# A change to a kernel

A Trainium2 kernel in raw Bass. Each change is traced through the code before it is run; then its result is given, and at the end why.

## The inputs

From the reference program:

~~~python
D_MODEL = 1024
BATCH = 1
SEQ = 1024
DEPTH = 1
CONV_CH = D_MODEL // 2
CONV_WIDTH = 31
N_HEADS = 8
HEAD_DIM = 64
ATTN_WIDTH = N_HEADS * HEAD_DIM
D_FF = ((8 * D_MODEL // 3 + 255) // 256) * 256
Q_BLOCK = 128
EPS = 1e-6
COL_SIZES = (2 * CONV_CH,
             ATTN_WIDTH,
             ATTN_WIDTH,
             ATTN_WIDTH,
             N_HEADS,
             D_MODEL,
             D_MODEL)
IN_COLS = sum(COL_SIZES)
COL_SPLITS = tuple(int(s) for s in np.cumsum(COL_SIZES)[:-1])
CTX_LEN = 256
GRID_W = 64
ATTN_HEADS = 4
ATTN_HEAD_DIM = 64
ATTN_V_DIM = 2 * ATTN_HEAD_DIM
ATTN_QK_W = ATTN_HEADS * 2 * ATTN_HEAD_DIM
ATTN_V_W = ATTN_HEADS * ATTN_V_DIM
CONV_W = 512
CONV_K = 3
MIX_W = ATTN_V_W + CONV_W
PROJ_W = 2 * ATTN_QK_W + ATTN_V_W + 3 * CONV_W
ROPE_BASE = 10000.0
ROT_AXIS = ATTN_HEAD_DIM // 2
N_EXPERTS = 16
CAP_FACTOR = 2
D_EXPERT = 1024
_drawn_inputs = setup_inputs
def setup_inputs(seed=0):
    out = dict(first_inputs(seed))
    for name, value in second_inputs(seed + 1).items():
        if name != "x":
            out[name + "_2"] = value
    return out
def setup_inputs(seed=0):
    import zlib
    import numpy as np
    out = dict(_drawn_inputs(seed))
    spreads = {}
    factors = {'g_conv_ln': 3.253,
     'b_conv_ln': 3.644,
     'g_q': 5.788,
     'g_k': 4.73,
     'norm_post_ffn_2': 4.774,
     'lambda_q1_2': 3.608,
     'lambda_q2_2': 8.0,
     'lambda_k2_2': 8.0,
     'subln_g_2': 5.965}
    for name, (base, spread) in spreads.items():
        noise = np.random.default_rng([zlib.crc32(name.encode()), seed]).standard_normal(out[name].shape)
        drawn = base * np.exp(spread * noise) if base else spread * noise
        out[name] = __import__('jax').numpy.asarray(drawn.astype(out[name].dtype))
    for name, factor in factors.items():
        out[name] = (out[name] * factor).astype(out[name].dtype)
    return out
~~~

## The kernel

This version passes the check below. Parts that the changes do not touch are left out, as marked.

~~~python
from contextlib import ExitStack
import numpy as np
import concourse.bass as bass
from concourse import mybir
ALU = mybir.AluOpType
ACT = mybir.ActivationFunctionType
F32 = mybir.dt.float32
F32R = mybir.dt.float32r
U32 = mybir.dt.uint32
AX = mybir.AxisListType
P = 128
S = 1024
D = 1024
NT = S // P
EPS = 1e-6
# ... lines 16 to 19 left out
CTX = 256
# ... lines 21 to 23 left out
class Queue:
    def __init__(self, engine, sem):
        self.engine, self.sem, self.count, self.seen = engine, sem, 0, {}
    def wait(self, *tickets):
        for t in tickets:
            if t is None:
                continue
            if isinstance(t, list):
                self.wait(*t)
                continue
            sem, value = t
            if self.seen.get(sem.name, 0) < value:
                self.seen[sem.name] = value
                self.engine.wait_ge(sem, value)
    def do(self, fn):
        self.count += 1
        fn(self.engine).then_inc(self.sem, 1)
        return self.sem, self.count
    def run(self, fn):
        fn(self.engine)
class Landing:
    def __init__(self, sem):
        self.sem, self.count = sem, 0
    def dma(self, queue, out, in_):
        self.count += 16
        queue.engine.dma_start(out, in_).then_inc(self.sem, 16)
        return self.sem, self.count
# ... lines 51 to 54 left out
def _program(nc, ctx, a, out):
    sem = lambda n: ctx.enter_context(nc.semaphore(n))
# ... lines 57 to 62 left out
    ps = ctx.enter_context(nc.psum_tensor("ps", [P, 8, 512], F32))
    dram = lambda n, *shape: nc.dram_tensor(n, shape, F32, kind="Internal").ap()
    xh_dram, ff_dram, x3_dram, mod_dram = (dram("xhat_scratch", S, D), dram("ff_scratch", S, D),
                                           dram("x3_scratch", S, D), dram("mod_scratch", 4, 6 * D))
    landings = {}
    def land(name):
        if name not in landings:
            landings[name] = Landing(sem("d_" + name))
        return landings[name]
# ... lines 72 to 83 left out
    reg = lambda kb, *shape: view(F32, kb, shape)
    regR = lambda kb, *shape: view(F32R, kb, shape)
    pair = lambda hi, lo, *shape: (regR(hi, *shape), regR(lo, *shape))
    mpos = [0]
    def m(*shape):
        n = int(np.prod(shape))
        v = misc[:, mpos[0]:mpos[0] + n]
        mpos[0] += n
        assert mpos[0] <= MISC, mpos
        if len(shape) == 2:
            v = v.rearrange("p (a b) -> p a b", a=shape[0])
        return v
    pe_now = lambda: (pe.sem, pe.count)
    everyone = lambda: [(q.sem, q.count) for q in (pe, dve, act, pool) if q.count]
    bfree = [None] * 8
    bnext = [0]
    def bank():
        b = bnext[0] % 8
        bnext[0] += 1
        pe.wait(bfree[b])
        return b
    def mm(o, l, r, start, stop, last):
        fn = lambda e: e.matmul(o, l, r, start=start, stop=stop, skip_group_check=True)
        return pe.do(fn) if last else pe.run(fn)
    def mm3(o, l, r, start, stop, last):
        mm(o, l[0], r[0], start, False, False)
        mm(o, l[0], r[1], False, False, False)
        return mm(o, l[1], r[0], False, stop, last)
    at = lambda p, *idx: (p[0][idx], p[1][idx])
    def tr(o, i, ident_, last):
        fn = lambda e: e.transpose(o, i, ident_)
        return pe.do(fn) if last else pe.run(fn)
    def split(src, dst, waits, free=None):
        hi, lo = dst
        act.wait(*waits)
        act.wait(free)
        t = act.do(lambda e: e.activation(hi, src, ACT.Copy))
        dve.wait(*waits)
        dve.wait(t, free)
        return dve.do(lambda e: e.tensor_tensor(lo, src, hi.bitcast(F32), ALU.subtract))
    def split_psum(src, dst, scale, waits, free=None):
        hi, lo = dst
        act.wait(*waits)
        act.wait(free)
# ... lines 128 to 132 left out
        dve.wait(t, free)
# ... lines 134 to 138 left out
    class Stream:
# ... lines 140 to 144 left out
        def add(self, *specs):
            self.specs += specs
        def load(self):
            while self.loaded < len(self.specs) and self.loaded < self.made + len(self.raw):
                i, r = self.loaded, self.loaded % len(self.raw)
                self.loaded += 1
                sp.wait(self.raw_free[r])
                off = 0
                for c, n, src in self.specs[i]:
                    v = reg(self.raw[r], self.size)[:, off:off + c * n]
                    self.landed[i] = land(f"{self.name}{r}").dma(sp, v.rearrange("p (c n) -> p c n", c=c), src)
                    off += c * n
                assert off <= self.size
# ... lines 158 to 163 left out
        def make(self, ahead):
            self.load()
            while (self.made < len(self.specs) and self.made <= self.used + ahead
# ... lines 167 to 170 left out
                dst = tuple(x[:, 0:n] for x in self.slot(p_))
# ... lines 172 to 177 left out
        def get(self, ahead=2):
            self.make(ahead)
            i = self.used
            self.used += 1
            assert i in self.ready
            pe.wait(self.ready[i])
            out_, off = [], 0
            for c, n, _ in self.specs[i]:
                out_.append(tuple(x[:, off:off + c * n].rearrange("p (c n) -> p c n", c=c)
                                  for x in self.slot(i % len(self.parts))))
                off += c * n
            return i % len(self.parts), out_
        def done(self, slot, ticket, ahead=1):
            self.part_free[slot] = ticket
    ident = m(P)
# ... lines 193 to 195 left out
    nhalf = m(64)
# ... lines 197 to 212 left out
    ws = Stream([153, 157, 161], [169, 177, 185], 1024, "w")
    for mt in range(4):
# ... lines 215 to 224 left out
    L = land("rows")
# ... lines 226 to 241 left out
    L = land("small")
# ... lines 243 to 262 left out
    bfree[b] = t
# ... lines 264 to 268 left out
    col = lambda name, i: colsA[:, where[name] + i:where[name] + i + 1]
# ... lines 270 to 283 left out
    def turned(scratch, dst, i0, i1, gains, biases, temps, t_xh, dst_free, gain_t=None):
        done = []
# ... lines 286 to 306 left out
    for i in range(8):
        act.wait(xa_t[i], t_ss[i - 2] if i > 1 else None)
        t_ss.append(act.do(lambda e: e.activation(reg(96 + 4 * (i % 2), D), xa(i), ACT.Square,
                                                  accum_out=ss[:, i:i + 1])))
    HT_done = []
    for i0 in (0, 4):
# ... lines 313 to 319 left out
    for mt in range(4):
        c = CA[:, mt, :]
        s, (wg,) = ws.get()
        for hf in range(2):
            pe.wait(HT_done[hf])
            h_ = slice(hf * 512, (hf + 1) * 512)
# ... lines 326 to 333 left out
        for hf in range(2):
            h_ = slice(hf * 512, (hf + 1) * 512)
# ... lines 336 to 339 left out
            t2 = dve.do(lambda e: e.tensor_tensor(c[:, h_], ps[:, b, :], c[:, h_], ALU.mult))
# ... lines 341 to 344 left out
    def conv_steps(n):
        for _ in range(n):
# ... lines 347 to 350 left out
            tap, ct = k // 4, k % 4
# ... lines 352 to 357 left out
            else:
                dve.wait(conv["t"][ct])
# ... lines 360 to 375 left out
    bfree[b] = t
# ... lines 377 to 395 left out
    SQ = [reg(86.0625 + 1 * j, 256) for j in range(2)]
    OM = [reg(88.0625, P), m(P)]
    PB = [reg(89 + 4 * j, 1024) for j in range(2)]
    PT = [reg(97 + 4 * j, 8, P) for j in range(2)]
# ... lines 400 to 427 left out
        bfree[b] = t_cc
        pool.wait(t_cc)
    def project(g):
# ... lines 431 to 435 left out
        for i in range(NT):
# ... lines 437 to 455 left out
            t2 = dve.do(lambda e: e.tensor_reduce(st4[j], SQ[j].rearrange("p (h d) -> p h d", h=4), AX.X, ALU.add))
            sq_rd[j] = t2
            dve.wait(t2)
            t2 = dve.do(lambda e: e.tensor_scalar(st4[j], st4[j], 1.0 / 64, EPS, ALU.mult, ALU.add))
            pool.wait(t2)
# ... lines 461 to 487 left out
        bfree[b] = ta
        return [ta, tv]
    def attention(g, ready):
        units = [(i, h) for i in range(NT) for h in range(2)]
        st = {}
        def qk(u):
            i, h = units[u]
            kw = (i + 1) * P
            b0 = 0 if u % 2 == 0 else 2
            pe.wait(bfree[b0], bfree[b0 + 1])
# ... lines 498 to 505 left out
            sv = ps[:, b0:b0 + 2, :].rearrange("p a b -> p (a b)")[:, 0:kw]
# ... lines 507 to 509 left out
            t2 = act.do(lambda e: e.activation(PB[j][:, 0:kw], sv, ACT.Exp, bias=nmax[j], accum_out=rsum[j]))
            bfree[b0] = bfree[b0 + 1] = t2
            st[u] = t2
        def turn_p(u):
            i, h = units[u]
            j = u % 2
            pe.wait(st[u])
            ts = []
            for c0 in range(0, i + 1, 4):
# ... lines 519 to 525 left out
                o, i_ = PT[j][:, c0:c0 + n, :].rearrange("p a b -> p (a b)"), ps[:, b, 0:n * P]
# ... lines 527 to 530 left out
            dve.wait(st[u])
            st[("r", u)] = dve.do(lambda e: e.reciprocal(rinv[j], rsum[j]))
            st[u] = (st[u], ts)
        def pv(u):
            i, h = units[u]
            j = u % 2
            te, ts = st[u]
            pe.wait(*ts)
# ... lines 539 to 542 left out
            dve.wait(t, st[("r", u)], om_free[i % 2])
# ... lines 544 to 547 left out
        def turn_o(i):
            pe.wait(st[("o", i)], bfree[7])
# ... lines 550 to 575 left out
    for mt in range(8):
        ws.add([(8, P, w_in[:, :, 2568 + mt * P:2568 + (mt + 1) * P])])
    for mt in range(8):
        cs = slice(mt * P, (mt + 1) * P)
# ... lines 580 to 583 left out
    for mt in range(8):
        s, (w,) = ws.get()
        for hf in range(2):
            h_ = slice(hf * 512, (hf + 1) * 512)
# ... lines 588 to 615 left out
    CN = (lambda ct: view(F32R, 100 if ct == 0 else 193 + 4 * (ct - 1) if ct < 3 else 165, [1024]),
# ... lines 617 to 620 left out
    for hf in range(2):
        b = bank()
        pe.wait(mean[hf])
        for ct in range(4):
# ... lines 625 to 627 left out
        t1 = dve.do(lambda e: e.tensor_scalar(r, ps[:, b, :], 1.0 / 512, EPS, ALU.mult, ALU.add))
        bfree[b] = t1
        act.wait(t1)
        t1 = act.do(lambda e: e.activation(r, r, ACT.Sqrt))
        dve.wait(t1)
        t1 = dve.do(lambda e: e.reciprocal(r, r))
        dve.wait(t1)
        for ct in range(4):
# ... lines 636 to 642 left out
    for ct, hf, v, tm in t_cn:
        act.wait(tm)
        t = act.do(lambda e: e.activation(v, v, ACT.Silu, bias=col("b_conv_ln", ct), scale=col("g_conv_ln", ct)))
        h_ = slice(hf * 512, (hf + 1) * 512)
# ... lines 647 to 651 left out
    for mt in range(8):
        s0, (wb_,) = ws.get()
        gbs = []
        for hf in range(2):
            h_ = slice(hf * 512, (hf + 1) * 512)
# ... lines 657 to 665 left out
        for hf in range(2):
            h_ = slice(hf * 512, (hf + 1) * 512)
            b2, b3 = bank(), bank()
            pe.wait(*CN_done, *OS_done)
            for k in range(4):
                t2 = mm3(ps[:, b2, :], at(wc_, slice(None), k), (CN[0](k)[:, h_], CN[1](k)[:, h_]), k == 0, k == 3,
# ... lines 672 to 676 left out
            dve.wait(t2, *GA_done)
# ... lines 678 to 688 left out
    X = reg(105, 8, 1024)
# ... lines 690 to 698 left out
    def residual(q, i, b, waits, square):
        qs = slice(q * 256, (q + 1) * 256)
        dve.wait(*waits)
        bfree[b] = dve.do(lambda e: e.tensor_tensor(X[:, i, qs], ps[:, b, 0:256], X[:, i, qs], ALU.add))
        if square:
            act.wait(bfree[b], jk_t[i % 2])
            jk_t[i % 2] = act.do(lambda e: e.activation(jk[i % 2], X[:, i, qs], ACT.Square,
                                                        accum_out=ss4[:, i, q:q + 1]))
# ... lines 707 to 726 left out
    def norm_start(scratch, free):
        out_ = []
        for i0 in (0, 4):
# ... lines 730 to 733 left out
            dve.wait(free)
            out_.append(xhat(lambda i: X[:, i, :], scratch, i0, i0 + 4, t_inv))
        return out_
# ... lines 737 to 741 left out
    for fs in groups:
        for f in fs:
            ws.add([(8, P, wfi[:, :, f * P:(f + 1) * P])], [(8, P, wfi[:, :, FF + f * P:FF + (f + 1) * P])])
            for _ in range(2 if f in (20, 21) else 1):
# ... lines 746 to 748 left out
        for q in range(4):
            qs = slice(q * 256, (q + 1) * 256)
            f0, f1 = fs[0], fs[-1] + 1
            ws.add([(3, 256, wfo[:, f0:f0 + 3, qs])], [(f1 - f0 - 3, 256, wfo[:, f0 + 3:f1, qs])])
    assert nada == 24
    ws.load()
    H2 = pair(0, 32, 8, 1024)
    scr = lambda i: reg(64 + 4 * i, D)
    t_xh = norm_start(scr, None)
    H2_free = pe_now()
    H2_done = [turned(scr, H2, i0, i0 + 4, lambda f: col("g_ffn", f), None, None, t_xh[i0 // 4], H2_free)
               for i0 in (0, 4)]
    scr_last = pe_now()
# ... lines 762 to 768 left out
    def ada():
        n_ = an[0]
        an[0] += 1
        j = n_ % 2
        s0, (w0,) = ws.get()
        s1, (w1,) = ws.get(1)
        b = bank()
        pe.wait(t_cv)
        for k in range(8):
            w = at(w0, slice(None), k) if k < 4 else at(w1, slice(None), k - 4)
            mm(ps[0:4, b, 0:256], cv[:, k, 0:4], w[0], k == 0, False, False)
            t = mm(ps[0:2, b, 0:256], cv[:, k, 0:2], w[1], False, k == 7, k == 7)
        ws.done(s0, t)
        ws.done(s1, t)
        dve.wait(t, arow_free[j])
        t = dve.do(lambda e: e.tensor_copy(arow[j][0:4, :], ps[0:4, b, 0:256]))
        bfree[b] = t
        pool.wait(t)
        arow_free[j] = land(f"mod{j}").dma(pool, mod_dram[:, n_ * 256:(n_ + 1) * 256], arow[j][0:4, :])
        mod_t[:] = (mod_t + [arow_free[j]])[-2:]
    for gi, fs in enumerate(groups):
        A = [pair(slots6[j], slots6[j] + 4, 1024) for j in range(len(fs))]
        a_free = pe_now()
        A_done = []
        for fi, f in enumerate(fs):
            s0, (wg,) = ws.get()
            vs = []
            for hf in range(2):
                pe.wait(H2_done[hf])
                h_ = slice(hf * 512, (hf + 1) * 512)
                v = ft[nt_[0] % 4]
                nt_[0] += 1
                b = bank()
                for k in range(8):
                    t = mm3(ps[:, b, :], at(wg, slice(None), k), at(H2, slice(None), k, h_), k == 0, k == 7, k == 7)
# ... lines 804 to 806 left out
                vs.append((v, t1, h_))
            ws.done(s0, t)
            s1, (wu,) = ws.get()
            for v, t1, h_ in vs:
                b = bank()
                for k in range(8):
                    t = mm3(ps[:, b, :], at(wu, slice(None), k), at(H2, slice(None), k, h_), k == 0, k == 7, k == 7)
                dve.wait(t1, t)
                t2 = dve.do(lambda e: e.tensor_tensor(v[0], ps[:, b, :], v[0], ALU.mult))
                bfree[b] = t2
                v[1] = split(v[0], (A[fi][0][:, h_], A[fi][1][:, h_]), [t2], a_free)
                A_done.append(v[1])
            ws.done(s1, t)
            for _ in range(2 if f in (20, 21) else 1):
                ada()
        last = gi == len(groups) - 1
        nf = len(fs)
        for q in range(4):
            s0, (w0,) = ws.get()
            s1, (w1,) = ws.get(1)
            pe.wait(*A_done)
            for i in range(NT):
                b = bank()
                for f in range(nf):
                    w = at(w0, slice(None), f) if f < 3 else at(w1, slice(None), f - 3)
                    t = mm3(ps[:, b, 0:256], (A[f][0][:, i * P:(i + 1) * P], A[f][1][:, i * P:(i + 1) * P]), w,
                            f == 0, f == nf - 1, f == nf - 1)
                if i == NT - 1:
                    ws.done(s0, t)
                    ws.done(s1, t)
                X_t[i] = residual(q, i, b, [t, X_t[i] if gi == 0 and q == 0 else None], last)
                if i == NT - 1:
                    ws.make(0)
    ffn_last = pe_now()
    w2 = a["w_in_2"][0].rearrange("(c p) n -> p c n", p=P)
    kspec = lambda mt: [(8, P, w2[:, :, 512 + mt * P:512 + (mt + 1) * P])]
# ... lines 843 to 853 stand in the diff
    mg, mgc, mg2 = m(8), m(8), m(8)
    pool.wait(*mod_t, ffn_last)
    lm = land("mrow")
    for r, (hi, lo) in enumerate(((0, 2), (1, 3))):
        for part, row in ((mrow[0], hi), (mrow[1], lo)):
            for n_, (d0, c0) in enumerate(((0, 0), (16, 3))[:2 - r]):
                src = mod_dram[row:row + 1, c0 * D:(c0 + 2) * D].rearrange("o (c p) -> (o c) p", p=P)
                lm.dma(pool, part[32 * r + d0:32 * r + d0 + 16, :], src)
    for d0, c0 in ((0, 0), (16, 3), (32, 0)):
        t = lm.dma(pool, mrow[2][d0:d0 + 16, :],
                   a["b_ada_2"][:, c0 * D:(c0 + 2) * D].rearrange("o (c p) -> (o c) p", p=P))
    dve.wait(t)
    t = dve.do(lambda e: e.tensor_tensor(mrow[0][0:48, :], mrow[0][0:48, :], mrow[1][0:48, :], ALU.add))
    dve.wait(t)
    t = dve.do(lambda e: e.tensor_tensor(mrow[0][0:48, :], mrow[0][0:48, :], mrow[2][0:48, :], ALU.add))
    pe.wait(t)
    b = bank()
    t = tr(ps[:, b, 0:48], mrow[0][0:48, :], ident[0:48, 0:48], True)
    dve.wait(t)
    t = dve.do(lambda e: e.tensor_copy(modT, ps[:, b, 0:48]))
    bfree[b] = t
    dve.wait(t)
    def gain(dst, name, c0):
        g0 = colsA[:, where[name]:where[name] + 8]
        return dve.do(lambda e: e.scalar_tensor_tensor(out=dst, in0=modT[:, c0:c0 + 8], scalar=1.0, in1=g0,
                                                       op0=ALU.add, op1=ALU.mult))
    gain(mg, "norm_pre_mix_2", 8)
    gain(mgc, "norm_pre_mix_2", 40)
    t_mg = gain(mg2, "norm_pre_ffn_2", 24)
    shift = lambda c0, f: modT[:, c0 + f:c0 + f + 1]
    iC = [m(1), m(1)]
    xc = [reg(96 + 4 * j, D) for j in range(2)]
    cin = a["ctx_2"].rearrange("o s d -> (o s) d")
    XC = pair(137, 145, 8, CTX)
    t_scC = []
    for j in range(2):
        tx = land(f"xc{j}").dma(pool, xc[j], cin[j * P:(j + 1) * P, :])
        act.wait(tx, ffn_last)
        t = act.do(lambda e: e.activation(reg(193 + 4 * j, D), xc[j], ACT.Square, accum_out=iC[j]))
        dve.wait(t)
        t = dve.do(lambda e: e.tensor_scalar(iC[j], iC[j], 1.0 / D, EPS, ALU.mult, ALU.add))
        pool.wait(t)
        t = pool.do(lambda e: e.tensor_tensor(iC[j], iC[j], nhalf[:, 0:1], ALU.pow))
        dve.wait(t)
        t_scC.append(dve.do(lambda e: e.tensor_scalar(xc[j], xc[j], iC[j], None, ALU.mult)))
    tmps = [[reg(193, 512), t_scC[1]], [reg(195, 512), t_scC[1]]]
    XC_done = turned(lambda i: xc[i], XC, 0, 2, lambda f: mgc[:, f:f + 1], lambda f: shift(32, f), tmps, t_scC,
                     ffn_last, t_mg)
    scr3 = lambda i: reg(64 + 4 * i, D)
    t_xh = norm_start(scr3, ffn_last)
    K2c = reg(193, 4, CTX)
    V2c = reg(197, 2, 512)
    kc_done = []
    for mt in range(4):
        s, (w,) = ws.get()
        pe.wait(*XC_done)
        b = bank()
        for k in range(8):
            t = mm3(ps[:, b, 0:CTX], at(w, slice(None), k), at(XC, slice(None), k), k == 0, k == 7, k == 7)
        ws.done(s, t)
        act.wait(t, *XC_done)
        bfree[b] = act.do(lambda e: e.copy(K2c[:, mt, :], ps[:, b, 0:CTX]))
        kc_done.append(bfree[b])
    for q in range(2):
        s0, (w0,) = ws.get()
        s1, (w1,) = ws.get(1)
        for i in range(2):
            b = bank()
            for k in range(8):
                w = at(w0, slice(None), k) if k < 4 else at(w1, slice(None), k - 4)
                t = mm3(ps[:, b, 0:256], at(XC, slice(None), k, slice(i * P, (i + 1) * P)), w, k == 0, k == 7, k == 7)
            act.wait(t)
            bfree[b] = act.do(lambda e: e.copy(V2c[:, i, q * 256:(q + 1) * 256], ps[:, b, 0:256]))
            kc_done.append(bfree[b])
        ws.done(s0, t)
        ws.done(s1, t)
    xc_last = pe_now()
    XN = pair(0, 32, 8, 1024)
    tmps = [[reg(96 + 2 * j, 512), xc_last] for j in range(4)]
    XN_done = [turned(scr3, XN, i0, i0 + 4, lambda f: mg[:, f:f + 1], lambda f: shift(0, f), tmps, t_xh[i0 // 4],
                      ffn_last, t_mg) for i0 in (0, 4)]
    scr3_last = pe_now()
    lx3 = land("x3out")
# ... lines 937 to 985 stand in the diff
    COS = reg(137, 1024)
    SIN = reg(141, 1024)
    QR = [reg(96 + 2 * j, 512) for j in range(4)]
    rot = m(P)
    pool.wait(xc_last)
    cl = land("cs")
    cl.dma(pool, COS, a["cos"])
    cl.dma(pool, rot, a["rot"])
    t_cs = cl.dma(pool, SIN, a["sin"])
    qr_free = [XN_done[1][-1]] * 4
    n = 0
    QK2_done = []
    pend = []
    def rope(j, t1, d, h_):
        pe.wait(t1, t_cs)
        b = bank()
        t = mm(ps[:, b, :], rot, QR[j], True, True, True)
        dve.wait(t, t_cs, t_x3)
        t2 = dve.do(lambda e: e.tensor_tensor(d, ps[:, b, :], SIN[:, h_], ALU.mult))
        bfree[b] = t2
        t3 = dve.do(lambda e: e.tensor_tensor(QR[j], QR[j], COS[:, h_], ALU.mult))
        dve.wait(t2, t3)
        t4 = dve.do(lambda e: e.tensor_tensor(d, d, QR[j], ALU.add))
        qr_free[j] = t4
        QK2_done.append(t4)
    for dst in (Q2, K2):
        for mt in range(4):
            s, (w,) = ws.get()
            for hf in range(2):
# ... lines 1015 to 1025 stand in the diff
                pend.append((j, t1, dst[:, mt, h_], h_))
            ws.done(s, t)
    V2_done = []
    for q in range(2):
        s0, (w0,) = ws.get()
        s1, (w1,) = ws.get(1)
        for i in range(8):
            b = bank()
            for k in range(8):
                w = at(w0, slice(None), k) if k < 4 else at(w1, slice(None), k - 4)
                t = mm3(ps[:, b, 0:256], at(XN, slice(None), k, slice(i * P, (i + 1) * P)), w, k == 0, k == 7, k == 7)
            if pend:
                rope(*pend.pop())
            act.wait(t, t_x3)
            bfree[b] = act.do(lambda e: e.copy(V2[:, i, q * 256:(q + 1) * 256], ps[:, b, 0:256]))
# ... lines 1041 to 1064 stand in the diff
        t_sg = gsl.dma(pool, lams[:, i * 64:(i + 1) * 64], a[nm].to_broadcast([P, 64]))
    dve.wait(t_sg)
    t_sg = dve.do(lambda e: e.tensor_scalar(subg[:, 1:2], subg[:, 0:1], 0.8, None, ALU.mult))
    t1 = dve.do(lambda e: e.tensor_tensor(lt[:, 0:64], lams[:, 0:64], lams[:, 64:128], ALU.mult))
    t2 = dve.do(lambda e: e.tensor_tensor(lt[:, 64:128], lams[:, 128:192], lams[:, 192:256], ALU.mult))
    dve.wait(t1, t2)
    t1 = dve.do(lambda e: e.tensor_reduce(lamc[:, 0:2], lt.rearrange("p (a b) -> p a b", a=2), AX.X, ALU.add))
    act.wait(t1)
    t1 = act.do(lambda e: e.activation(lamc[:, 2:4], lamc[:, 0:2], ACT.Exp))
    dve.wait(t1)
    t1 = dve.do(lambda e: e.tensor_tensor(lamc[:, 4:5], lamc[:, 3:4], lamc[:, 2:3], ALU.subtract))
    dve.wait(t1)
# ... lines 1077 to 1087 stand in the diff
        cs = slice(chunk * D, (chunk + 1) * D)
        lg.dma(pool, dst, mod_dram[0:1, cs].to_broadcast([P, D]))
        lg.dma(pool, tmp[0], mod_dram[2:3, cs].to_broadcast([P, D]))
        lg.dma(pool, tmp[1], a["b_ada_2"][:, cs].to_broadcast([P, D]))
        t = lg.dma(pool, tmp[2], a[norm].to_broadcast([P, D]))
        dve.wait(t)
        t = dve.do(lambda e: e.tensor_tensor(dst, dst, tmp[0], ALU.add))
        dve.wait(t)
        t = dve.do(lambda e: e.tensor_tensor(dst, dst, tmp[1], ALU.add))
        dve.wait(t)
# ... lines 1098 to 1138 stand in the diff
        b = 6 + tb67[0] % 2
# ... lines 1140 to 1183 stand in the diff
        j = u % 2
# ... lines 1185 to 1228 stand in the diff
    for i in range(NT):
        j = i % 2
        b0 = 2 * (i % 4)
        pe.wait(bfree[b0], bfree[b0 + 1], *MXa_done, *MXc_done)
        for q in range(2):
            for k in range(8):
                t = mm3(ps[:, b0 + q, :], at(MX, slice(None), k, slice(i * P, (i + 1) * P)),
                        at(wv[k], slice(None), 0, slice(q * 512, (q + 1) * 512)), k == 0, k == 7, k == 7)
        v = ps[:, b0:b0 + 2, :].rearrange("p a b -> p (a b)")
        act.wait(t, att2_last, X4_t[i - 2] if i > 1 else None)
        t1 = act.do(lambda e: e.activation(junk[j], v, ACT.Square, accum_out=mst[j][:, 0:1]))
        dve.wait(t1)
        t1 = dve.do(lambda e: e.tensor_scalar(mst[j][:, 0:1], mst[j][:, 0:1], 1.0 / D, EPS, ALU.mult, ALU.add))
        pool.wait(t1)
        t1 = pool.do(lambda e: e.tensor_tensor(mst[j][:, 1:2], mst[j][:, 0:1], nhalf[:, 0:1], ALU.pow))
        dve.wait(t1, t_G1, tmp_free[j])
        t2 = dve.do(lambda e: e.scalar_tensor_tensor(out=tmp[j], in0=v, scalar=mst[j][:, 1:2], in1=G1,
                                                     op0=ALU.mult, op1=ALU.mult))
        bfree[b0] = bfree[b0 + 1] = t2
        dve.wait(t2, X3_in[i])
        t3 = dve.do(lambda e: e.tensor_tensor(Xt(i), Xt(i), tmp[j], ALU.add))
        tmp_free[j] = t3
        act.wait(t3, t1)
        X4_t.append(act.do(lambda e: e.activation(junk[j], Xt(i), ACT.Square, accum_out=ss[:, i:i + 1])))
    wo2_last = pe_now()
    XM = pair(0, 32, 8, 1024)
    lst = land("xhd")
    for i0 in (0, 4):
        t_inv = rms_inv(i0, i0 + 4, 1024.0, X4_t[i0:i0 + 4])
        if i0:
            dve.wait(wo2_last)
        else:
            dve.wait(*[wo.ready[k] for k in range(8)])
        t_xh = xhat(Xt, scr4, i0, i0 + 4, t_inv)
        pool.wait(t_xh)
        for i in range(i0, i0 + 4):
# ... lines 1265 to 1283 stand in the diff
            for q in range(2):
                for k in (0, 4):
                    es.add([(4, 512, w[:, k:k + 4, q * 512:(q + 1) * 512])])
# ... lines 1287 to 1295 stand in the diff
    mx8 = reg(74.5, 8)
    ix8 = reg(75, P).bitcast(U32)
    top = reg(75.5, P)
    ixf = reg(76, P)
    gT = m(NE)
    iT = m(NE).bitcast(U32)
    pe.wait(t_wr, *XM_done)
    b = bank()
    for i in range(NT):
        for k in range(8):
            t = mm3(ps[:, b, i * NE:(i + 1) * NE], at(XM, slice(None), k, slice(i * P, (i + 1) * P)),
                    at(wrs, slice(None), k), k == 0, k == 7, i == 7 and k == 7)
    router_mm = t
    v = ps[:, b, 0:P].rearrange("p (a b) -> p a b", a=8)
    bc = lambda x: x.rearrange("p (a o) -> p a o", o=1).to_broadcast([P, 8, NE])
    dve.wait(t)
    t = dve.do(lambda e: e.tensor_reduce(mx8, v, AX.X, ALU.max))
    dve.wait(t)
    t = dve.do(lambda e: e.tensor_tensor(lg, v, bc(mx8), ALU.subtract))
    bfree[b] = t
    act.wait(t)
    t = act.do(lambda e: e.activation(lg, lg, ACT.Exp))
    dve.wait(t)
    t = dve.do(lambda e: e.tensor_reduce(mx8, lg, AX.X, ALU.add))
    dve.wait(t)
    t = dve.do(lambda e: e.reciprocal(mx8, mx8))
    dve.wait(t)
    t = dve.do(lambda e: e.tensor_tensor(lg, lg, bc(mx8), ALU.mult))
    pe.wait(t)
    for hf in range(2):
        b = bank()
        for i in range(4):
            t = tr(ps[0:NE, b, i * P:(i + 1) * P], lg[:, hf * 4 + i, :], ident, i == 3)
        dve.wait(t, scr4_last, t_xhd)
        t = dve.do(lambda e: e.tensor_copy(affT[0:NE, hf * 512:(hf + 1) * 512], ps[0:NE, b, :]))
        bfree[b] = t
    dve.wait(t)
    src, dst = affT, w1_
    for r in range(CAP // 8):
# ... lines 1335 to 1338 left out
        t = dve.do(lambda e: e.match_replace(dst[0:NE, :], top[0:NE, rs_], src[0:NE, :], -1.0))
        dve.wait(t)
        src, dst = dst, src
    t = dve.do(lambda e: e.tensor_copy(ixf[0:NE, :], ix8[0:NE, :]))
    pe.wait(t)
    b = bank()
    tr(ps[:, b, 0:NE], top[0:NE, :], ident[0:NE, 0:NE], False)
    t = tr(ps[:, b, NE:2 * NE], ixf[0:NE, :], ident[0:NE, 0:NE], True)
# ... lines 1347 to 1349 left out
    bfree[b] = t_iT
    route_last = pe_now()
    es.part_free = [router_mm] * 3
    XS = [reg(96 + 4 * j, D) for j in range(2)]
    XST = [pair(48 + 8 * j, 52 + 8 * j, 8, P) for j in range(2)]
    HIT = [pair(64 + 8 * j, 68 + 8 * j, 8, P) for j in range(2)]
    HID = [reg(105 + 4 * j, D) for j in range(2)]
    YS = [reg(113 + 4 * j, D) for j in range(3)]
# ... lines 1358 to 1361 left out
    scl_ = land("scat")
    def gather(e_):
        j = e_ % 2
        pool.wait(t_iT, t_xhd, xs_free[j], wo2_last)
        lg_ = land(f"xs{j}")
        lg_.count += 16
        pool.engine.indirect_dma_start(
            XS[j], None, xh_dram, bass.IndirectOffsetOnAxis(ap=iT[:, e_:e_ + 1], axis=0),
            bounds_check=S - 1).then_inc(lg_.sem, 16)
        xs_t[e_] = (lg_.sem, lg_.count)
    xst_t = {}
    def expert_x(e_):
# ... lines 1374 to 1376 left out
        for g_ in range(2):
            b = bank()
            for f in range(4):
                t = tr(ps[:, b, f * P:(f + 1) * P], XS[j][:, (g_ * 4 + f) * P:(g_ * 4 + f + 1) * P], ident, f == 3)
# ... lines 1381 to 1383 left out
            for f in range(4):
                ff_ = g_ * 4 + f
                t2 = act.do(lambda e: e.activation(vv[:, f, :], ps[:, b, f * P:(f + 1) * P], ACT.Identity,
                                                   bias=shift(16, ff_), scale=mg2[:, ff_:ff_ + 1]))
            bfree[b] = t2
            v[1] = split(vv, at(XST[j], slice(None), slice(g_ * 4, g_ * 4 + 4)), [t2],
                         [hid_t.get(e_ - 2), router_mm])
            tt_.append(v[1])
# ... lines 1392 to 1396 left out
    for e_ in range(NE):
# ... lines 1398 to 1400 left out
        for n_ in range(4):
# ... lines 1402 to 1409 left out
            if n_ < 2:
                h_ = HID[j][:, n_ * 512:(n_ + 1) * 512]
# ... lines 1412 to 1415 left out
            else:
                h_ = HID[j][:, (n_ - 2) * 512:(n_ - 1) * 512]
                dve.wait(bs[n_ - 2], t)
                t2 = dve.do(lambda e: e.tensor_tensor(h_, ps[:, b, :], h_, ALU.mult))
# ... lines 1420 to 1454 left out
        pool.engine.indirect_dma_start(
            ff_dram, bass.IndirectOffsetOnAxis(ap=iT[:, e_:e_ + 1], axis=0), YS[jy], None,
            bounds_check=S - 1, compute_op=ALU.add).then_inc(scl_.sem, 16)
# ... lines 1458 to 1463 left out
    for i in range(NT):
# ... lines 1465 to 1469 left out
        t1 = jk_t[i % 2] = act.do(lambda e: e.activation(jk2, f_, ACT.Square, accum_out=ss[:, i:i + 1]))
        t_inv = rms_inv(i, i + 1, 1024.0, [t1])
        dve.wait(t_inv, t_G2)
        t2 = dve.do(lambda e: e.scalar_tensor_tensor(out=f_, in0=f_, scalar=inv[:, i:i + 1], in1=G2,
                                                     op0=ALU.mult, op1=ALU.mult))
        dve.wait(t2)
# ... lines 1476 to 1514 left out
~~~

## The check

Each version is built for the chip and then run in the instruction-level simulator with its race detector on. The run must end, and the outputs must be finite and agree with the reference within bounds. A version can fail by a data race, a semaphore race, a deadlock, NaN or inf, wrong values, a read of memory that it has not written, or a refusal by the build. The simulator fills memory that was never written with NaN and refuses most reads of bytes that still belong to an earlier tile.

## Change 1, to the kernel above

~~~diff
--- before.py
+++ after.py
@@ -843,11 +843,11 @@
     vspec = lambda q: ([(4, 256, w2[:, 0:4, 1024 + q * 256:1024 + (q + 1) * 256])],
                        [(4, 256, w2[:, 4:8, 1024 + q * 256:1024 + (q + 1) * 256])])
     ws.add(*[kspec(mt) for mt in range(4)], *vspec(0), *vspec(1))
+    ws.add(*[[(8, P, w2[:, :, mt * P:(mt + 1) * P])] for mt in range(4)], *[kspec(mt) for mt in range(4)],
+           *vspec(0), *vspec(1))
     for ct in range(4):
         for o in (2048, 2560, 1536):
             ws.add([(8, P, w2[:, :, o + ct * P:o + (ct + 1) * P])])
-    ws.add(*[[(8, P, w2[:, :, mt * P:(mt + 1) * P])] for mt in range(4)], *[kspec(mt) for mt in range(4)],
-           *vspec(0), *vspec(1))
     ws.load()
     mrow = [reg(104, P), reg(104.5, P), reg(167, P)]
     modT = m(48)
@@ -937,49 +937,6 @@
     pool.wait(*[X_t[i] for i in range(8)], t_xh)
     for i in range(8):
         t_x3 = lx3.dma(pool, x3_dram[i * P:(i + 1) * P, :], X[:, i, :])
-    CV = lambda ct: reg(80 + 4 * ct, 1024)
-    U = [reg(145 + 4 * j, 1024) for j in range(2)]
-    u_free = [xc_last, xc_last]
-    CV_done = []
-    for ct in range(4):
-        u = U[ct % 2]
-        o = CV(ct)
-        ps_ = []
-        t4s, t5s = [], []
-        for n_ in range(3):
-            s, (w,) = ws.get()
-            for hf in range(2):
-                pe.wait(XN_done[hf])
-                h_ = slice(hf * 512, (hf + 1) * 512)
-                b = bank()
-                for k in range(8):
-                    t = mm3(ps[:, b, :], at(w, slice(None), k), at(XN, slice(None), k, h_), k == 0, k == 7, k == 7)
-                if n_ == 0:
-                    act.wait(t, u_free[ct % 2])
-                    bfree[b] = act.do(lambda e: e.copy(u[:, h_], ps[:, b, :]))
-                    t4s.append(bfree[b])
-                elif n_ == 1:
-                    dve.wait(t, t4s[hf])
-                    bfree[b] = dve.do(lambda e: e.tensor_tensor(u[:, h_], ps[:, b, :], u[:, h_], ALU.mult))
-                    t5s.append(bfree[b])
-                else:
-                    ps_.append((b, t, h_))
-            ws.done(s, t)
-            if n_ == 1:
-                wcol = lambda w_: col("conv_w", w_ * 4 + ct)
-                dve.wait(*t5s, scr3_last)
-                t = dve.do(lambda e: e.tensor_scalar(o, u, wcol(1), None, ALU.mult))
-                dve.wait(t)
-                t = dve.do(lambda e: e.scalar_tensor_tensor(out=o[:, 1:], in0=u[:, 0:S - 1], scalar=wcol(0),
-                                                            in1=o[:, 1:], op0=ALU.mult, op1=ALU.add))
-                dve.wait(t)
-                tc = dve.do(lambda e: e.scalar_tensor_tensor(out=o[:, 0:S - 1], in0=u[:, 1:], scalar=wcol(2),
-                                                             in1=o[:, 0:S - 1], op0=ALU.mult, op1=ALU.add))
-                u_free[ct % 2] = tc
-        for b, t, h_ in ps_:
-            dve.wait(t, tc)
-            bfree[b] = dve.do(lambda e: e.tensor_tensor(o[:, h_], ps[:, b, :], o[:, h_], ALU.mult))
-            CV_done.append(bfree[b])
     Q2 = reg(64, 4, 1024)
     K2 = reg(105, 4, 1024)
     V2 = reg(121, 8, 512)
@@ -1015,11 +972,13 @@
                 h_ = slice(hf * 512, (hf + 1) * 512)
                 j = n % 4
                 n += 1
+                pe.wait(XN_done[hf])
                 b = bank()
                 for k in range(8):
                     t = mm3(ps[:, b, :], at(w, slice(None), k), at(XN, slice(None), k, h_), k == 0, k == 7, k == 7)
                 act.wait(t, qr_free[j])
-                t1 = act.do(lambda e: e.copy(QR[j], ps[:, b, :]))
+                sc_ = 0.125 if dst is Q2 else 1.0
+                t1 = act.do(lambda e: e.activation(QR[j], ps[:, b, :], ACT.Copy, scale=sc_))
                 bfree[b] = t1
                 if pend:
                     rope(*pend.pop())
@@ -1041,24 +1000,85 @@
             V2_done.append(bfree[b])
         ws.done(s0, t)
         ws.done(s1, t)
+    stacks = [dict(Q=[regR(o, 1024), regR(o + 4, 1024)], K=[regR(o + 8, 1280), regR(o + 13, 1280)],
+                   L=regR(o + 18, 1280)) for o in (80, 137)]
+    lo_half, hi_half = slice(0, 64), slice(64, 128)
+    def build(h, free):
+        sk = stacks[h % 2]
+        out_ = []
+        for mp, (own, other) in enumerate(((lo_half, hi_half), (hi_half, lo_half))):
+            q_, qs, ks, kl = Q2[own, h, :], sk["Q"][mp], sk["K"][mp], sk["L"]
+            act.wait(free, QK2_done, kc_done)
+            t1 = act.do(lambda e: e.activation(qs[own, :], q_, ACT.Copy))
+            dve.wait(t1)
+            out_.append(dve.do(lambda e: e.tensor_tensor(qs[other, :], q_, qs[own, :].bitcast(F32), ALU.subtract)))
+            for k_, c in ((K2[own, h, :], slice(0, 1024)), (K2c[own, h, :], slice(1024, 1280))):
+                t1 = act.do(lambda e: e.activation(ks[own, c], k_, ACT.Copy))
+                pool.wait(t1)
+                out_.append(pool.do(lambda e: e.tensor_tensor(kl[own, c], k_, ks[own, c].bitcast(F32),
+                                                              ALU.subtract)))
+                out_.append(act.do(lambda e: e.activation(ks[other, c], k_, ACT.Copy)))
+        return out_
+    SK_done = {0: build(0, None)}
+    CV = lambda ct: reg(137 + 4 * ct, 1024)
+    u = reg(165, 1024)
+    u_free = [QK2_done]
+    CV_done = []
+    for ct in range(4):
+        o = CV(ct)
+        ps_ = []
+        t4s, t5s = [], []
+        for n_ in range(3):
+            s, (w,) = ws.get()
+            for hf in range(2):
+                pe.wait(XN_done[hf])
+                h_ = slice(hf * 512, (hf + 1) * 512)
+                b = bank()
+                for k in range(8):
+                    t = mm3(ps[:, b, :], at(w, slice(None), k), at(XN, slice(None), k, h_), k == 0, k == 7, k == 7)
+                if n_ == 0:
+                    act.wait(t, u_free[0])
+                    bfree[b] = act.do(lambda e: e.copy(u[:, h_], ps[:, b, :]))
+                    t4s.append(bfree[b])
+                elif n_ == 1:
+                    dve.wait(t, t4s[hf])
+                    bfree[b] = dve.do(lambda e: e.tensor_tensor(u[:, h_], ps[:, b, :], u[:, h_], ALU.mult))
+                    t5s.append(bfree[b])
+                else:
+                    ps_.append((b, t, h_))
+            ws.done(s, t)
+            if n_ == 1:
+                wcol = lambda w_: col("conv_w", w_ * 4 + ct)
+                dve.wait(*t5s, scr3_last)
+                t = dve.do(lambda e: e.tensor_scalar(o, u, wcol(1), None, ALU.mult))
+                dve.wait(t)
+                t = dve.do(lambda e: e.scalar_tensor_tensor(out=o[:, 1:], in0=u[:, 0:S - 1], scalar=wcol(0),
+                                                            in1=o[:, 1:], op0=ALU.mult, op1=ALU.add))
+                dve.wait(t)
+                tc = dve.do(lambda e: e.scalar_tensor_tensor(out=o[:, 0:S - 1], in0=u[:, 1:], scalar=wcol(2),
+                                                             in1=o[:, 0:S - 1], op0=ALU.mult, op1=ALU.add))
+                u_free[0] = tc
+        for b, t, h_ in ps_:
+            dve.wait(t, tc)
+            bfree[b] = dve.do(lambda e: e.tensor_tensor(o[:, h_], ps[:, b, :], o[:, h_], ALU.mult))
+            CV_done.append(bfree[b])
     xn_last = pe_now()
     assert ws.used == len(ws.specs)
     w_idle = ws.ready[len(ws.specs) - 1]
     MX = pair(0, 32, 8, 1024)
-    PA = [[reg(153 + 10 * j, 1280), reg(158 + 10 * j, 1280)] for j in range(2)]
-    PT2 = [reg(173, 10, P), reg(178, 10, P)]
-    OM2 = [reg(183 + 0.5 * j, P) for j in range(2)]
-    SQ2 = reg(184, P)
-    lams = reg(145, 256)
-    lt = reg(146, 128)
+    PA = [[reg(160 + 10 * j, 1280), reg(165 + 10 * j, 1280)] for j in range(3)]
+    PTa = [reg(64, 8, P), reg(105, 8, P)]
+    PTb = [reg(103, 2, P), reg(104, 2, P)]
+    OM2 = [reg(190 + 0.5 * j, P) for j in range(2)]
+    SQ2 = reg(191, P)
+    lams = reg(191.5, 256)
+    lt = reg(192.5, 128)
     lamc = m(8)
-    m8 = [[m(1), m(1)], [m(1), m(1)]]
-    s8 = [[m(1), m(1)], [m(1), m(1)]]
-    r8 = [[m(2), m(2)], [m(2), m(2)]]
+    pairs = lambda n: [[m(1), m(1)] for _ in range(n)]
+    m8, s8, r8 = pairs(3), pairs(3), pairs(3)
     sub_ss = [m(1), m(1)]
-    sub_iv = [m(1), m(1)]
     subg = m(2)
-    pool.wait(*CV_done)
+    pool.wait(w_idle)
     gsl = land("subg")
     gsl.dma(pool, subg[:, 0:1], a["subln_g_2"].rearrange("o d -> d o"))
     for i, nm in enumerate(("lambda_q1_2", "lambda_k1_2", "lambda_q2_2", "lambda_k2_2")):
@@ -1077,11 +1097,14 @@
     t_lam = dve.do(lambda e: e.tensor_scalar(lamc[:, 5:6], lamc[:, 4:5], -0.2, None, ALU.add))
     nlam = lamc[:, 5:6]
     MXc_done = [split(CV(ct), at(MX, slice(None), 4 + ct), [*CV_done], xn_last) for ct in range(4)]
+    SK_done[1] = build(1, MXc_done)
     Xt = lambda i: reg(80 + 4 * i, D) if i < 4 else reg(137 + 4 * (i - 4), D)
     G1, G2 = reg(96, D), reg(125, D)
-    gtmp = [reg(100, D), reg(185, D), reg(189, D)]
-    pool.wait(*MXc_done, xn_last, t_lam, *QK2_done, t_x3)
-    X3_in = [land(f"xr{i}").dma(pool, Xt(i), x3_dram[i * P:(i + 1) * P, :]) for i in range(8)]
+    X3_in = []
+    def x3_back(i0, i1, free):
+        pool.wait(free)
+        for i in range(i0, i1):
+            X3_in.append(land(f"xr{i}").dma(pool, Xt(i), x3_dram[i * P:(i + 1) * P, :]))
     def mod_row(dst, chunk, norm, tmp, free, name):
         pool.wait(*free)
         lg = land(name)
@@ -1098,41 +1121,38 @@
         return dve.do(lambda e: e.tensor_tensor(dst, dst, tmp[2], ALU.mult))
     units = [(h, i) for h in range(4) for i in range(NT)]
     st = {}
-    p_free = [None, None]
-    pt2_free = [None, None]
+    p_free, pt2_free, om2_free = [None] * 3, [None] * 2, [None] * 2
     sq_free = [None]
     def scores(u, mp):
         h, i = units[u]
-        j = u % 2
+        j = u % 3
+        sk = stacks[h % 2]
         b0 = 3 * mp
-        pe.wait(bfree[b0], bfree[b0 + 1], bfree[b0 + 2])
+        pe.wait(bfree[b0], bfree[b0 + 1], bfree[b0 + 2], SK_done[h])
         r = slice(mp * 64, mp * 64 + 64)
-        q_ = Q2[r, h, i * P:(i + 1) * P]
-        mm(ps[:, b0, :], q_, K2[r, h, 0:512], True, True, False)
-        mm(ps[:, b0 + 1, :], q_, K2[r, h, 512:1024], True, True, False)
-        t = mm(ps[:, b0 + 2, 0:CTX], q_, K2c[r, h, :], True, True, True)
+        q_ = sk["Q"][mp][:, i * P:(i + 1) * P]
+        for c in range(3):
+            cs = slice(c * 512, min(c * 512 + 512, 1280))
+            o = ps[:, b0 + c, 0:cs.stop - cs.start]
+            mm(o, q_, sk["K"][mp][:, cs], True, False, False)
+            t = mm(o, q_[r, :], sk["L"][r, cs], False, True, c == 2)
         sv = ps[:, b0:b0 + 3, :].rearrange("p a b -> p (a b)")[:, 0:1280]
         dve.wait(t)
         t1 = dve.do(lambda e: e.tensor_reduce(m8[j][mp], sv, AX.X, ALU.max, negate=True))
-        dve.wait(t1)
-        t1 = dve.do(lambda e: e.tensor_scalar(m8[j][mp], m8[j][mp], 0.125, None, ALU.mult))
         act.wait(t1, p_free[j], w_idle)
-        t2 = act.do(lambda e: e.activation(PA[j][mp], sv, ACT.Exp, bias=m8[j][mp], scale=0.125,
-                                           accum_out=s8[j][mp]))
+        t2 = act.do(lambda e: e.activation(PA[j][mp], sv, ACT.Exp, bias=m8[j][mp], accum_out=s8[j][mp]))
         bfree[b0] = bfree[b0 + 1] = bfree[b0 + 2] = t2
         st[("e", u, mp)] = t2
     def combine(u):
-        j = u % 2
-        dve.wait(st[("e", u, 0)])
-        t0 = dve.do(lambda e: e.reciprocal(r8[j][0][:, 0:1], s8[j][0]))
-        dve.wait(st[("e", u, 1)])
-        t1 = dve.do(lambda e: e.reciprocal(r8[j][1][:, 0:1], s8[j][1]))
-        dve.wait(t1, t_lam)
-        t1 = dve.do(lambda e: e.tensor_scalar(r8[j][1][:, 1:2], r8[j][1][:, 0:1], nlam, None, ALU.mult))
-        dve.wait(t0)
-        t2 = dve.do(lambda e: e.tensor_scalar(PA[j][0], PA[j][0], r8[j][0][:, 0:1], None, ALU.mult))
-        dve.wait(t1, t2)
-        st[u] = dve.do(lambda e: e.scalar_tensor_tensor(out=PA[j][0], in0=PA[j][1], scalar=r8[j][1][:, 1:2],
+        j = u % 3
+        r_, s_ = r8[j], s8[j]
+        dve.wait(st[("e", u, 0)], st[("e", u, 1)], t_lam)
+        t1 = dve.do(lambda e: e.reciprocal(r_[1], s_[1]))
+        st[("r", u)] = dve.do(lambda e: e.reciprocal(r_[0], s_[0]))
+        dve.wait(t1)
+        t1 = dve.do(lambda e: e.tensor_scalar(r_[1], r_[1], s_[0], nlam, ALU.mult, ALU.mult))
+        dve.wait(t1)
+        st[u] = dve.do(lambda e: e.scalar_tensor_tensor(out=PA[j][0], in0=PA[j][1], scalar=r_[1],
                                                         in1=PA[j][0], op0=ALU.mult, op1=ALU.add))
     tb67 = [0]
     def bank67():
@@ -1140,44 +1160,41 @@
         tb67[0] += 1
         pe.wait(bfree[b])
         return b
-    def turn_p2(u):
+    def turn_p2(u, groups_):
         j = u % 2
         pe.wait(st[u])
-        ts = []
-        for c0 in (0, 4, 8):
+        for c0 in groups_:
             n = min(4, 10 - c0)
             b = bank67()
             for c in range(n):
-                t = tr(ps[:, b, c * P:(c + 1) * P], PA[j][0][:, (c0 + c) * P:(c0 + c + 1) * P], ident, c == n - 1)
-            o, i_ = PT2[j][:, c0:c0 + n, :].rearrange("p a b -> p (a b)"), ps[:, b, 0:n * P]
-            act.wait(t, pt2_free[j])
+                t = tr(ps[:, b, c * P:(c + 1) * P], PA[u % 3][0][:, (c0 + c) * P:(c0 + c + 1) * P], ident, c == n - 1)
+            o = PTa[j][:, c0:c0 + n, :] if c0 < 8 else PTb[j]
+            o, i_ = o.rearrange("p a b -> p (a b)"), ps[:, b, 0:n * P]
+            act.wait(t, pt2_free[j], SK_done[0], SK_done[1])
             bfree[b] = act.do(lambda e: e.copy(o, i_))
-            ts.append(bfree[b])
-        p_free[j] = t
-        st[("t", u)] = ts
+            st[("t", u, c0)] = bfree[b]
+        p_free[u % 3] = t
     def pv2(u):
         h, i = units[u]
         j = u % 2
         b = bank67()
         for c in range(10):
-            pe.wait(st[("t", u)][c // 4])
+            pe.wait(st[("t", u, c // 4 * 4)])
             v_ = V2[:, c, h * P:(h + 1) * P] if c < 8 else V2c[:, c - 8, h * P:(h + 1) * P]
-            t = mm(ps[:, b, 0:P], PT2[j][:, c, :], v_, c == 0, c == 9, c == 9)
+            w_ = PTa[j][:, c, :] if c < 8 else PTb[j][:, c - 8, :]
+            t = mm(ps[:, b, 0:P], w_, v_, c == 0, c == 9, c == 9)
         pt2_free[j] = t
-        act.wait(t, sq_free[0])
-        t1 = act.do(lambda e: e.activation(SQ2, ps[:, b, 0:P], ACT.Square, accum_out=sub_ss[j]))
+        act.wait(t, st[("r", u)], om2_free[j])
+        bfree[b] = act.do(lambda e: e.activation(OM2[j], ps[:, b, 0:P], ACT.Copy, scale=r8[u % 3][0]))
+        act.wait(bfree[b], sq_free[0])
+        t1 = act.do(lambda e: e.activation(SQ2, OM2[j], ACT.Square, accum_out=sub_ss[j]))
         sq_free[0] = t1
-        dve.wait(t1)
-        t1 = dve.do(lambda e: e.tensor_scalar(sub_ss[j], sub_ss[j], 1.0 / P, EPS, ALU.mult, ALU.add))
         pool.wait(t1)
-        t1 = pool.do(lambda e: e.tensor_tensor(sub_iv[j], sub_ss[j], nhalf[:, 0:1], ALU.pow))
-        st[("s", u)] = (b, t1)
-    def scale_o(u):
-        j = u % 2
-        b, t1 = st[("s", u)]
-        dve.wait(t1, st.get(("o", u - 2)))
-        bfree[b] = dve.do(lambda e: e.tensor_scalar(OM2[j], ps[:, b, 0:P], sub_iv[j], None, ALU.mult))
-        st[("m", u)] = bfree[b]
+        t1 = pool.do(lambda e: e.tensor_scalar(sub_ss[j], sub_ss[j], 1.0 / P, EPS, ALU.mult, ALU.add))
+        pool.wait(t1)
+        t1 = pool.do(lambda e: e.tensor_tensor(sub_ss[j], sub_ss[j], nhalf[:, 0:1], ALU.pow))
+        pool.wait(t1)
+        st[("m", u)] = pool.do(lambda e: e.tensor_scalar(OM2[j], OM2[j], sub_ss[j], None, ALU.mult))
     MXa_done = []
     def fin2(u):
         h, i = units[u]
@@ -1185,44 +1202,48 @@
         b = bank67()
         pe.wait(st[("m", u)])
         t = tr(ps[:, b, 0:P], OM2[j], ident, True)
-        st[("o", u)] = t
+        om2_free[j] = t
         bfree[b] = split_psum(ps[:, b, 0:P], at(MX, slice(None), h, slice(i * P, (i + 1) * P)), subg[:, 1:2],
                               [t, t_sg])
         MXa_done.append(bfree[b])
+    wo2 = a["w_out_2"][0].rearrange("(c p) n -> p c n", p=P)
+    wo = Stream([68, 72, 76, 109, 113], [121, 129, 153, 161, 169, 177, 185, 193], 1024, "o", None)
+    wo.add(*[[(1, 1024, wo2[:, k:k + 1, :])] for k in range(8)])
+    gtmp = [reg(72, D), reg(76, D), reg(113, D)]
     pe.wait(*QK2_done, *V2_done, *kc_done, *[x for x in bfree if x])
     nu = len(units)
-    for mp in range(2):
-        scores(0, mp)
-    combine(0)
-    for u in range(nu):
-        if u + 1 < nu:
-            scores(u + 1, 0)
-        if u >= 1:
-            scale_o(u - 1)
-        turn_p2(u)
-        if u >= 1:
-            fin2(u - 1)
-        if u + 1 < nu:
-            scores(u + 1, 1)
-        pv2(u)
-        if u + 1 < nu:
-            combine(u + 1)
-        if u == 8:
-            t_G1 = mod_row(G1, 2, "norm_post_mix_2", gtmp, [*MXc_done, w_idle], "g1")
-    scale_o(nu - 1)
-    fin2(nu - 1)
+    for u in range(nu + 3):
+        if u < nu:
+            scores(u, 0)
+        if 1 <= u <= nu:
+            combine(u - 1)
+        if 2 <= u <= nu + 1:
+            turn_p2(u - 2, (0, 4))
+        if u < nu:
+            scores(u, 1)
+        if 2 <= u <= nu + 1:
+            turn_p2(u - 2, (8,))
+        if u >= 3:
+            fin2(u - 3)
+        if 2 <= u <= nu + 1:
+            pv2(u - 2)
+        if u in (NT + 1, 2 * NT + 1):
+            h = u // NT + 1
+            SK_done[h] = build(h, pe_now())
+        if u == 3 * NT + 1:
+            b0_free = pe_now()
+            x3_back(0, 4, b0_free)
+            t_G1 = mod_row(G1, 2, "norm_post_mix_2", gtmp, [b0_free, SK_done[3]], "g1")
+            wo.raw_free = [t_G1] * 5
+            wo.load()
     att2_last = pe_now()
-    wo2 = a["w_out_2"][0].rearrange("(c p) n -> p c n", p=P)
-    wk = [64, 72, 105, 113, 121, 129, 153, 161]
-    wo = Stream([169, 173, 177, 181], wk, 1024, "o", None)
-    wo.raw_free = [[t_G1, att2_last]] * 4
+    x3_back(4, 8, att2_last)
     wo.part_free = [[att2_last, *MXa_done[-1:]]] * 8
-    wo.add(*[[(1, 1024, wo2[:, k:k + 1, :])] for k in range(8)])
     wo.make(8)
     wv = [wo.get(8)[1][0] for _ in range(8)]
-    tmp = [reg(185 + 4 * j, D) for j in range(2)]
-    junk = [reg(193 + 4 * j, D) for j in range(2)]
-    scr4 = lambda i: reg(169 + 4 * i, D) if i < 4 else reg(105 + 4 * (i - 4), D)
+    tmp = [reg(64, D), reg(105, D)]
+    junk = [reg(100, D), reg(117, D)]
+    scr4 = lambda i: reg((68, 72, 76, 109)[i], D) if i < 4 else reg(121 + 4 * (i - 4), D)
     mst = [m(2), m(2)]
     tmp_free = [att2_last, att2_last]
     X4_t = []
@@ -1265,19 +1286,19 @@
             t_xhd = lst.dma(pool, xh_dram[i * P:(i + 1) * P, :], scr4(i))
         if i0 == 0:
             t_xh0 = t_xh
-    tmps = [[reg(185 + 2 * j, 512), X4_t[-1]] for j in range(4)]
+    tmps = [[reg(o, 512), X4_t] for o in (64, 66, 105, 107)]
     XM_done = turned(scr4, XM, 0, 4, lambda f: mg2[:, f:f + 1], lambda f: shift(16, f), tmps, t_xh0, wo2_last)
     XM_done += turned(scr4, XM, 4, 8, lambda f: mg2[:, f:f + 1], lambda f: shift(16, f), tmps, t_xh, wo2_last)
     scr4_last = pe_now()
-    zero = reg(64, D)
-    dve.wait(wo2_last)
+    zero = reg(117, D)
+    dve.wait(X4_t)
     t = dve.do(lambda e: e.memset(zero, 0.0))
     pool.wait(t)
     lz = land("ffz")
     for i in range(NT):
         t_ffz = lz.dma(pool, ff_dram[i * P:(i + 1) * P, :], zero)
     es = Stream([153, 161, 169, 177, 185, 193], [0, 16, 32], 2048, "e", None)
-    es.raw_free = [[scr4_last, t_xhd, *XM_done, X4_t[-1]]] * 6
+    es.raw_free = [wo2_last] * 6
     for e_ in range(NE):
         for nm in ("w_gate_2", "w_up_2", "w_down_2"):
             w = a[nm][0, e_].rearrange("(c p) n -> p c n", p=P)
@@ -1287,9 +1308,9 @@
     es.load()
     wr = reg(72, 8, NE)
     wrs = pair(72.5, 73, 8, NE)
-    pool.wait(wo2_last)
+    pool.wait(scr4_last, t_xhd)
     t_wr = land("wr").dma(pool, wr, a["w_router_2"][0].rearrange("(c p) n -> p c n", p=P))
-    t_wr = split(wr, wrs, [t_wr, wo2_last])
+    t_wr = split(wr, wrs, [t_wr, scr4_last, t_xhd])
     affT = reg(105, 1024)
     w1_ = reg(109, 1024)
     lg = reg(74, 8, NE)
~~~

### Trace

1. Hunks in order.
 - ws specs: the Q, K and V weights now come before the 12 conv weights.
 - The conv block moves after V2. CV goes from 80 to 137 (KiB), and `u` becomes one buffer at 165.
 - The Q copy gains scale 0.125, and `pe.wait(XN_done[hf])` is added.
 - New `stacks` at 80 and 137, 23 KiB each, filled by `build`.
 - PA becomes three sets at 160..190. PTa is at 64/105, PTb at 103/104, OM2 at 190, SQ2 at 191, lams at 191.5, lt at 192.5. The pool wait before lams changes from `*CV_done` to `w_idle`.
 - `x3_back` splits the X3 reload. `scores`, `combine`, `turn_p2`, `pv2` and the unit loop are rewritten.
 - wo raw/parts, tmp, junk, scr4, XM tmps, zero, es.raw_free and the wr waits change.

2. Spec order. Gets after the context part run 4 Q, 4 K, 2+2 V, then 12 conv. The adds are now in that order, with conv as 2048, 2560, 1536 per ct. The counts match.

3. Rope over scr3. Q2 (64..80) overwrites scr3 slots. `rope` waits for a later PE ticket `t`, and matmuls complete in order, so the transposes that read scr3 have finished. K2 and V2 cover X, and `t_x3` closes both.

4. `build(0, None)` writes 80..103 over QR (96..104). ACT waits on all of `QK2_done`, whose last ticket is the final rope add. DVE and Pool follow ACT's t1. Both DVE inputs start in the same quadrant (`own`), and only the output is in the other half. A `[128]` Q against duplicated K gives (qh+ql)·kh, and `q_[r, :]` with `L[r]` adds qh·kl. The third chunk is 1024..1280, 256 columns. Softmax scaling is carried by the 0.125 on Q.

5. Conv at its new place. CV(0), CV(1) cover COS and SIN (137..145). The first `u` copy waits for `QK2_done`, and DVE then waits `t4s` and `t5s`, so the last COS/SIN read is over. `u` is reused only after `u_free[0] = tc`. `build(1, MXc_done)` overwrites CV and the raw area 153..160 after the splits that read CV, and CV itself came after PE used the last weights.

6. lams. Question: who last uses 191.5..192.5 before `gsl.dma(pool, lams...)`? The stream is `Stream([153, 157, 161], [169, 177, 185], 1024, "w")`. A part holds hi and lo of 1024 floats, 8 KiB, so the third is 185..193, with one of its 4 KiB halves at 189..193. Every conv weight is `(8, P, ...)`, 1024 floats, and fills it. lams (256 floats, 1 KiB) lands on floats 640..895 of that half, which are k chunks 5 and 6.

7. What orders that DMA after the matmuls? The printed line is `pool.wait(w_idle)`, with `w_idle = ws.ready[len(ws.specs) - 1]`. `get` does `pe.wait(self.ready[i])` before PE reads a part, so `ready` says that the part was filled, not that PE has read it. With n specs, the third part holds one of n-3, n-2, n-1. `get` uses ahead=2, so at the get of n-3 the condition `self.made <= self.used + ahead` allows n-1 to be made, subject to the left-out remainder. Its slot was freed by n-4. The three conv matmul groups of ct=3 (2048, 2560, 1536) are then all still to run when `w_idle` can be met. If the third part holds n-1, PE's read necessarily starts after `w_idle`, on any schedule of the making.

8. Could Pool be held by another wait? Its latest waits before this one are `xc_last` and the t1 tickets of `build(0)`. Those come from ACT work that waits only for `QK2_done` and `kc_done`, all before the conv matmuls. The removed line was `pool.wait(*CV_done)`. A CV_done ticket follows PE's last matmul, so that line would have ordered the DMA behind PE. Nothing printed replaces it. The wait on `t_sg` is a consumer wait, after the DMA has landed. The first `gsl.dma` writes only `subg`. So PE's read of the third part and the lams DMA write are unordered; the write may also put lambda vectors in place of weights.

9. Units loop. At u=0 scores use banks 0..5 and PA[0]; at u=2 turn_p2(0) uses banks 6, 7, 6 and pv2(0) takes 7. At u=3 scores(3) reuse PA[0] with p_free from `turn_p2(0, (8,))`. fin2(0) takes its next bank, whose `bfree` is already set. At u=34 only fin2(31) runs. r8[j] is rewritten by combine(u) after an exp ticket that stands on ACT behind pv2(u-3)'s Copy. OM2 waits for `om2_free[j]`. No cycle appears.

10. Stack reuse. u=9 builds head 2 into stack 0 (last used at u=7) behind `pe_now()`, and u=17 builds head 3 into stack 1 (last used at u=15). At u=25 stack 0 is free after u=23, and x3_back writes 80..96. gtmp (72, 76, 113) waits for `SK_done[3]`. The wo raw slots wait `t_G1`.

11. PA over `u` and the ws parts. exp waits `w_idle`, but also follows a PE score ticket, and PE had waited on every `bfree`, CV's included. That second ordering is what makes `w_idle` sufficient there; the Pool DMA of step 7 has no such PE link.

12. Tail. scr4(0..3) sits on wo raw slots and waits for `wo.ready`; scr4(4..7) waits `wo2_last`. wr waits `scr4_last, t_xhd`. zero (117..121) waits X4_t and later meets YS[1]. The YS waits are left out, so nothing is claimed about them. es raw slots (153..201) lie over wo parts only, and `wo2_last` covers those.

13. Forecast. One fault stands: lams at 191.5 lies inside the weight part 185..193, and its DMA is released by a fill ticket while PE's conv reads of that part are ordered by nothing. Wrong values could follow from it, but the race detector should meet the unordered pair first. A data race is expected.

Verdict before the run: it fails with a data race (chance of passing: 5 in 100).

### Result

The version failed with a data race.

~~~text
RaceCondition: Single-core race (core 0)
WRITE(f196096_256_16924) without proper synchronization with prior op READ(r173056_6144_51) which is PE instruction #10424, but this WRITE is only synchronized with PE instructions through #10406. The current op is SDMA packets on SWDGE queue 0 (qPoolDynamic) engines 0,1,2,3,4,5,6,7,8,9,10,11,12,13,14,15 (#55 on engine 0).
Prior Instruction I-16759 :  PE Matmult out=[dt.float32@ps_set+1024:[[4096, 128], [1, 512]]] in=[dt.float32r@r0_8192_127_set+5120:[[8192, 128], [1, 512]], dt.float32r@r173056_6144_51_set+5760:[[6144, 128], [1, 128]]] start_tensor_calc=False stop_tensor_calc=False tile_size=(128, 128) tile_position=(0, 0) 
Current Instruction I-16928 :  PL DMACopy out=[dt.float32@f196096_256_16924_set:[[256, 128], [1, 64]]] in=[dt.float32@in_lambda_q1_2_dram_set:[[0, 128], [1, 64]]] queue=qPoolDynamic mode=Copy oob_is_err=True cce_op=AluOpType.bypass single_packet=False ant_dge_precooked=False  update:S[d_subg]+=16
~~~

## Trying a fix

Steps 6 to 8 found this: the `lambda_q1_2` DMA writes byte 196096 (191.5 KiB), and PE #10424 reads weights at 173056 + 4 * 5760, the same byte. Pool was synchronized with PE only through #10406; `w_idle` is a fill ticket. `xn_last` supplies the missing order.

~~~diff
--- before.py
+++ after.py
@@ -1079,5 +1079,5 @@
     sub_ss = [m(1), m(1)]
     subg = m(2)
-    pool.wait(w_idle)
+    pool.wait(w_idle, xn_last)
     gsl = land("subg")
     gsl.dma(pool, subg[:, 0:1], a["subln_g_2"].rearrange("o d -> d o"))
~~~

`xn_last` is taken after the last conv matmul, so every PE read of the three weight parts ends before Pool issues the lams DMAs; lt is written only after them. PE's conv work needs nothing that Pool issues later, so no cycle arises. The remaining risk is a second fault hidden behind this one, likeliest in the moved buffers of the tail, where G2 at 125 meets scr4(5) and some waits are left out. Chance of passing: 77 in 100.

The patched version failed with a data race.

~~~text
RaceCondition: Serialization hazard (Pool instruction with Q7 core 4 reading SBUF partitions 64-79 then Pool instruction with Q7 core 0 reading SBUF partitions 64-79): the earlier instruction is Pool instruction #210 and engine Pool is only synchronized with Pool instructions through #209 when the current instruction issues; two Q7 cores both reading, or both writing, the same 16 SBUF partitions at the same time can corrupt data and hang the Pool engine (seen on trn2 hardware). Make the Pool engine wait for the earlier instruction's completion before it issues the current one.
Earlier instruction:
[cut]
~~~

### A second try, on top of the first

The reported lams race is gone; a fault behind it shows. The message is cut before the instructions, so the match is read from the code. At u=9 `build(2, pe_now())` follows `pv2(7)`, whose last Pool op scales all of OM2: core 4 has partitions 64-79. Its ticket is awaited only by `fin2(7)` at u=10; Pool itself waited just through the pow before it, likely #209. The added upper-half subtract `kl[own, c]` starts at partition 64, so core 0 reads 64-79. `pe_now()` does not cover `pv2(7)`'s scale, which PE awaits only in `fin2(7)`. The reverse slip is in `pv2(8)`: its first Pool op follows that subtract, and `SK_done[2]` is not awaited before head 2's scores. Both recur at u=17. One repair is to make Pool wait for its own previous instruction at both crossings; waiting in `build` and `pv2` covers all heads.

~~~diff
--- before.py
+++ after.py
@@ -1015,5 +1015,5 @@
             for k_, c in ((K2[own, h, :], slice(0, 1024)), (K2c[own, h, :], slice(1024, 1280))):
                 t1 = act.do(lambda e: e.activation(ks[own, c], k_, ACT.Copy))
-                pool.wait(t1)
+                pool.wait(t1, (pool.sem, pool.count))
                 out_.append(pool.do(lambda e: e.tensor_tensor(kl[own, c], k_, ks[own, c].bitcast(F32),
                                                               ALU.subtract)))
@@ -1190,5 +1190,5 @@
         t1 = act.do(lambda e: e.activation(SQ2, OM2[j], ACT.Square, accum_out=sub_ss[j]))
         sq_free[0] = t1
-        pool.wait(t1)
+        pool.wait(t1, (pool.sem, pool.count))
         t1 = pool.do(lambda e: e.tensor_scalar(sub_ss[j], sub_ss[j], 1.0 / P, EPS, ALU.mult, ALU.add))
         pool.wait(t1)
~~~

Each wait names a count that Pool's already issued compute instructions reach, so no cycle can form, and both the change from full to upper-half operands and the change back are separated by a completed instruction. Buffers and arithmetic stay as they were. What may still fail is the rearranged tail, where G2 at 125 overlaps scr4(5), and the waits of G2 and YS are left out. Chance of passing: 77 in 100.

The patched version passed the check.

The run confirms that the two patches together pass in the simulator; the patched version was not run on a chip, and neither hunk of the second patch was tested alone. They cure both faults and keep the change. They also add order: Pool's self-wait is needed at the first upper-half subtract of the builds at u=9 and u=17, and in `pv2(8)` and `pv2(16)`, yet stands at all subtracts and units, giving up overlap between Pool instructions.

## Why change 1 failed

A write must be ordered after every earlier read of its bytes, by the code and the first message. `ready` marks a fill; the old `pool.wait(*CV_done)` followed PE's last conv matmul.

The second rule concerns Pool alone: consecutive Pool instructions are no barrier between Q7 cores (the Trainium skill, "GPSIMD Engine Reference"). The cores are counted from the operand's start partition, so an instruction that starts at 64 gives partitions 64-79 to core 0, and one that starts at 0 gives them to core 4. Two such instructions, if both read or both write those partitions, need a wait or an explicit drain between them, adjacent or not. The kernel before the change had no `build`: the only Pool compute instruction in its `scores` to `fin2` code was the full-partition pow, so one core kept those partitions.

A chip would be exposed too. Engines meet only through semaphores (the Trainium skill, "Trainium Architecture — The Big Picture"), so lambda values could replace conv weights; the Pool hazard is real on trn2.

The trace in hindsight. The forecast was right about the first failure, and steps 6 to 8 decided it. The geometry recounts: 189 + 2.5 = 191.5, third part 185..193, stacks 80..103 and 137..160, nu + 3 = 35 trips. Step 7 left open which spec sat in the third part; the gap of 18 instructions makes n-3 likely. The refill condition is partly left out. Step 13 counted one fault, but a second lay in the unit loop: steps 4 and 10 followed `build` by bytes, start quadrants and engine tickets, and did not ask which Q7 core serves a partition when full and upper-half Pool instructions meet. The pass of the patched version settles the unit loop and tail for the simulator, the unprinted `YS` waits included.

To carry over. When a buffer is moved onto a weight stream's part and its wait is changed, check that the waits before the new write cover the last matmul that reads that part, directly or through another engine; a `ready` ticket alone marks only the fill. When Pool compute instructions with different start partitions touch the same 16 partitions, as upper-half work between full-partition work does, check on both sides that Pool's waits, direct or through another engine, cover the earlier instruction's completion.
